# A change to a kernel

A Trainium2 kernel in Tile. Each change is traced through the code before it is run; then its result is given, and at the end why.

## The inputs

From the reference program:

~~~python
D_MODEL = 1024
BATCH = 1
SEQ = 512
DEPTH = 2
GRID_W = 64
CTX_LEN = 256
N_BRANCH = 4
BRANCH_W = 512
HY_CH = 512
HY_ORDER = 2
HY_BANDS = 16
HY_EMB = 1 + 2 * HY_BANDS
HY_FFN = 64
HY_MIN_DECAY = 3.07
HY_MAX_DECAY = 15.35
GA_HEADS = 4
GA_KV = 2
GA_HD = 128
ML_HEADS = 4
ML_HD = 128
ML_CHUNK = 64
ML_GATES = 2 * 2 * ML_HEADS
WA_HEADS = 8
WA_KV = 2
WA_HD = 64
WINDOW = 128
Q_BLOCK = 128
ROPE_BASE = 10000.0
D_FF = 4 * D_MODEL
EPS = 1e-6
NEG_INF = -1e30
HY_COLS = 3 * HY_CH
GA_COLS = (GA_HEADS + 2 * GA_KV) * GA_HD
ML_COLS = 4 * ML_HEADS * ML_HD + ML_GATES
WA_COLS = (WA_HEADS + 2 * WA_KV) * WA_HD
GATE_COLS = N_BRANCH * D_MODEL
N_IN = HY_COLS + GA_COLS + ML_COLS + WA_COLS + GATE_COLS
kernel_name = "hybrid_parallel_gated_diffusion_block"
_first_inputs = setup_inputs
_narrow_inputs = setup_inputs
~~~

The reference program's inputs, by name, type and shape:

~~~text
x: float32 [1, 512, 1024]
c: float32 [1, 1024]
ctx: float32 [1, 256, 1024]
c_ctx: float32 [1024]
w_mod: float32 [2, 1024, 6144]
b_mod: float32 [2, 6144]
ln1_g: float32 [2, 1024]
ln2_g: float32 [2, 1024]
w_in: float32 [2, 1024, 9488]
hy_conv_w: float32 [2, 3, 1536]
hy_conv_b: float32 [2, 1536]
hy_pe_w1: float32 [2, 33, 64]
hy_pe_b1: float32 [2, 64]
hy_freq: float32 [2, 2, 64]
hy_pe_w2: float32 [2, 64, 64]
hy_pe_b2: float32 [2, 64]
hy_pe_w3: float32 [2, 64, 2048]
hy_decay: float32 [2, 2048]
hy_skip: float32 [2, 2, 512]
ga_q_g: float32 [2, 128]
ga_k_g: float32 [2, 128]
ml_conv_w: float32 [2, 3, 1024]
ml_conv_b: float32 [2, 1024]
ml_gate_b: float32 [2, 16]
ml_norm_g: float32 [2, 512]
wa_sink: float32 [2, 8]
w_up: float32 [2, 4, 512, 1024]
w_out: float32 [2, 1024, 1024]
mlp_w1: float32 [2, 1024, 4096]
mlp_b1: float32 [2, 4096]
mlp_w2: float32 [2, 4096, 1024]
mlp_b2: float32 [2, 1024]
final_g: float32 [1024]
~~~

## The kernel

This version passes the check below. Parts that the changes do not touch are left out, as marked.

~~~python
import itertools
import math
from collections import deque
from contextlib import ExitStack
import numpy as np
import concourse.bass as bass
import concourse.tile as tile
from concourse import mybir
from concourse._compat import with_exitstack
F32 = mybir.dt.float32
F32R = mybir.dt.float32r
I32 = mybir.dt.int32
AF = mybir.ActivationFunctionType
ALU = mybir.AluOpType
AX = mybir.AxisListType
PSUM = bass.MemoryType.PSUM
DRAM = bass.MemoryType.DRAM
P = 128
D = 1024
KD = D // P
SEQ = 512
CTX = 256
TOT = SEQ + CTX
DEPTH = 2
EPS = 1e-6
NEG = -1e30
HY0, GA0, ML0, WA0, GT0 = 0, 1536, 2560, 4624, 5392
LAT = (0, SEQ)
CTXS = (SEQ, CTX)
NT, NS = 17, 8
LEAD = 7.0
PACE = {"hy0": 6, "hy1": 0}
WT = {"wa1": 4.0, "wa2": 1.2, "waq": 6.0, "wak": 3.0, "gap": 5.0, "gaq": 2.0, "ga1": 4.0, "ga2": 1.4, "gas": 6.0,
     "mla": 5.0, "mlb": 3.5, "mlc": 1.7, "mld": 4.0, "mlh": 5.0, "ml1": 1.0, "ml2": 5.0, "ml3": 2.5, "hy1": 3.0, "hy2": 1.6, "hy3": 4.5, "hy4": 5.0, "hy5": 3.0,
     "sp1": 3.0, "sp2": 2.5, "sp3": 1.2, "sp4": 0.5, "eager": 1, "hold": 0.5, "lr": 7.0, "ns": 2.5, "nm": 3.0}
MAGIC = 12582912.0
class Unit:
    def __init__(self, lab, body, pre=None, kind=None, end=False, after=0.0):
        self.lab, self.body, self.pre, self.kind, self.end, self.after = lab, body, pre, kind, end, after
        self.loaded = False
VROWS = [
# ... lines 42 to 45 left out
def host_constants():
# ... lines 47 to 50 left out
    c["mask_w"] = np.where(np.abs(s - rel) <= P, 0.0, NEG).astype(f4)
    pos = np.arange(SEQ)
    row, col = (pos // 64).astype(f4), (pos % 64).astype(f4)
    for nm, hd in (("ga", 128), ("wa", 64)):
        q = hd // 4
        inv = (np.float32(10000.0) ** (-np.arange(q, dtype=f4) / f4(q))).astype(f4)
        cos, sin = np.zeros((P, SEQ), f4), np.zeros((P, SEQ), f4)
        for p in range(P):
            d = p % hd
# ... lines 60 to 63 left out
    for n in (SEQ, CTX):
        N = 2 * n
# ... lines 66 to 87 left out
def hybrid_block(ctx: ExitStack, tc: tile.TileContext, I, C, out, dbg=None, stop=None):
    nc = tc.nc
    dbg = dbg or {}
    cp = ctx.enter_context(tc.tile_pool(name="const", bufs=1))
    hp = ctx.enter_context(tc.tile_pool(name="hpool", bufs=1))
    rp = ctx.enter_context(tc.tile_pool(name="raw", bufs=4))
    wp = ctx.enter_context(tc.tile_pool(name="wsplit", bufs=6))
    sp = ctx.enter_context(tc.tile_pool(name="slots", bufs=1))
    tp = ctx.enter_context(tc.tile_pool(name="tiny", bufs=18))
    pp = ctx.enter_context(tc.tile_pool(name="psum", bufs=1, space=PSUM))
    dp = ctx.enter_context(tc.tile_pool(name="scratch", bufs=1, space=DRAM))
    cnt, ph, clk, last, busy = [0], ["pre"], [0.0], [None], [False]
    def uid(s):
        cnt[0] += 1
        return f"{ph[0]}__{s}_{cnt[0]}"
    def slot(dt=F32, name="s"):
        return sp.tile([P, TOT], dt, tag="t", name=uid(name), bufs=NT)
    def big(dt=F32, name="s"):
        return sp.tile([P, 1024], dt, tag="s", name=uid(name), bufs=NS)
    def tiny(w, name="t"):
        return tp.tile([P, w], F32, tag=f"t{w}", name=uid(name))
    def p2():
        return pp.tile([P, 1024], F32, tag="p2", name=uid("p2"), bufs=2)
    def p1():
        return pp.tile([P, 512], F32, tag="p1", name=uid("p1"), bufs=2)
    def pf1():
        return pp.tile([P, 512], F32, tag="m", name=uid("m"), bufs=2)
    def yslot():
        return sp.tile([P, TOT], F32R, tag="y", name=uid("y"), bufs=8)
    def fslot(name):
        return sp.tile([P, TOT], F32, tag="y", name=uid(name), bufs=8)
    def gslot():
        return sp.tile([P, TOT], F32, tag="g", name=uid("g"), bufs=4)
    def acc_tile(segs, filler=False):
        if filler:
            return [(t0, n, pf1()[:, :n]) for t0, n in segs]
        w, t = span(segs), p2()
        return [(w.start, w.stop - w.start, t[:, w])]
    def dram(shape, name):
        return dp.tile(shape, F32, tag=name, name=name)
    def dump(name, ap, dst=None):
        if name in dbg:
            nc.sync.dma_start(dbg[name] if dst is None else dst(dbg[name]), ap)
    def const(name, shape, src=None, dt=F32, eng=None):
        t = cp.tile(shape, dt, tag=name, name=name)
        if src is not None:
            (eng or nc.sync).dma_start(t, src)
        return t
    def ts(o, i, a, b, op0, op1=None, eng=None):
        if op1 is None:
            (eng or nc.vector).tensor_scalar(o, i, a, None, op0)
        else:
            (eng or nc.vector).tensor_scalar(o, i, a, b, op0, op1)
    def tt(o, a, b, op, eng=None):
        (eng or nc.vector).tensor_tensor(o, a, b, op)
    def stt(o, a, s, b, op0, op1):
        nc.vector.scalar_tensor_tensor(o, a, s, b, op0, op1)
    def act(o, i, f, bias=0.0, scale=1.0, accum=None):
        if accum is None:
            nc.scalar.activation(o, i, f, bias=bias, scale=scale)
        else:
            nc.scalar.activation(o, i, f, bias=bias, scale=scale, accum_out=accum)
    def low(H, L, src, heng=None, leng=None):
        if heng is nc.vector:
            nc.vector.tensor_copy(H, src)
        else:
            nc.scalar.copy(H, src)
        tt(L, src, H.bitcast(F32), ALU.subtract, eng=leng)
    def after(ins, prev):
        if prev is not None:
            tc.add_manual_dep(ins.ins, prev.ins.name, mybir.DependencyInfo(
                mybir.DependencyClass.NoSync, mybir.DependencyReason.DATA), reason="order")
    def in_order(ins, cost):
        after(ins, last[0])
        last[0] = ins
        clk[0] += cost
    def mm(ps, a, b, start, stop_, pos=None):
        n = int(np.prod(ps.shape[1:]))
        if a.dtype == F32R:
            cost = n * (0.43e-3 if n >= 256 else 1.7e-3)
        else:
            cost = max(n * 1.7e-3, 0.214)
        if pos is None:
            in_order(nc.tensor.matmul(ps, lhsT=a, rhs=b, start=start, stop=stop_), cost)
        else:
            in_order(nc.tensor.matmul(ps, lhsT=a, rhs=b, start=start, stop=stop_, tile_position=pos),
                     cost * ps.shape[0] / P)
    def mm3(ps, a, b, start, stop_):
        mm(ps, a[0], b[0], start, False)
        mm(ps, a[0], b[1], False, False)
        mm(ps, a[1], b[0], False, stop_)
    def tr(o, i):
        n = i.partition_size() if hasattr(i, "partition_size") else i.shape[0]
        in_order(nc.tensor.transpose(o, i, ident[:n, :n]), 0.109)
# ... lines 182 to 193 left out
    accd = dram([KD, P, TOT], "accd")
    rowd = [dram([8, 776], f"rowd{l}") for l in range(DEPTH)]
    spec = {}
    for l, n in ((0, SEQ), (0, CTX), (1, SEQ)):
        spec[l, n] = dram([2, 4, n // P, 2, P, P], f"spec{l}_{n}")
    vbase, r0 = {}, 0
    for nm, cnt_ in VROWS:
# ... lines 201 to 203 left out
    EARLY = 56
    def load_vectors(l):
        vt = cp.tile([P, 256], F32, tag=f"vec{l}", name=f"vec{l}")
        raw = []
        def loads(early, eng):
            if not raw:
                raw.extend([slot(name="vraw"), slot(name="vraw")])
                nc.gpsimd.memset(raw[1][:, :P], 0.0)
            for nm, k in VROWS:
# ... lines 213 to 220 left out
                o = 0
                while o < k:
                    m = min(k - o, P - (b + o) % P)
                    ins = eng.dma_start(raw[(b + o) // P][(b + o) % P : (b + o) % P + m, :P], src[o : o + m, :])
                    if not early:
                        after(ins, newest[0])
                    o += m
        def turn(early):
            ps = p1()
            if early:
                tr(ps[:, 0:EARLY], raw[0][0:EARLY, :P])
                nc.vector.tensor_copy(vt[:, 0:EARLY], ps[:, 0:EARLY])
                return
            for j in range(2):
                tr(ps[:, j * P : (j + 1) * P], raw[j][:, :P])
            nc.vector.tensor_copy(vt[:, EARLY:256], ps[:, EARLY:256])
        return vt, loads, turn
    def vcol(vt, nm, i=0):
        b = vbase[nm] + i
        return vt[:, b : b + 1]
    def rawtile():
        return rp.tile([P, 512], F32, tag="raw", name=uid("raw"))
    def whalf():
        return [wp.tile([P, 512], F32R, tag=f"w{x}", name=uid(f"w{x}")).rearrange("p (k n) -> p k n", k=4) for x in "HL"]
    newest = [None]
    def load(src):
        raw = rawtile().rearrange("p (k n) -> p k n", k=4)
        if callable(src):
            src(raw)
        else:
            newest[0] = nc.sync.dma_start(raw, src.rearrange("(k p) n -> p k n", p=P))
        H, L = whalf()
        low(H, L, raw, leng=nc.gpsimd)
        return H, L
    def wcols(src, x):
        return src[512 * x : 512 * x + 512]
    def proj(ps, halves, mov):
        last_ = len(halves) - 1
        for x, half in enumerate(halves):
            if half is None:
                continue
            H, L = half
            for t0, n, ap in ps:
                for a, c in [(t0, n)] if n <= 512 else [(t0, 512), (t0 + 512, n - 512)]:
                    for k in range(4):
                        bH, bL = mov(4 * x + k)
                        mm3(ap[:, a - t0 : a - t0 + c], (H[:, k, :], L[:, k, :]), (bH[:, a : a + c], bL[:, a : a + c]),
                            x == 0 and k == 0, x == last_ and k == 3)
                    yield 0.0
    def now(g):
        for lat in g:
            clk[0] += lat or 0.0
    def span(segs):
        a = min(s[0] for s in segs)
        b = max(s[0] + s[1] for s in segs)
        return slice(a, b)
    def rsqrt_cols(o, src, n, scale=1.0):
        a, y, t = tiny(8, "ra"), tiny(8, "ry"), tiny(8, "rt")
        A, Y, T = a[:, :n], y[:, :n], t[:, :n]
        ts(A, src, scale, EPS, ALU.mult, ALU.add)
        ts(Y.bitcast(I32), A.bitcast(I32), -0.5, float(0x5F3759DF), ALU.mult, ALU.add)
        ts(A, A, -0.5, None, ALU.mult)
        for i in range(3):
            tt(T, Y, Y, ALU.mult)
            tt(T, T, A, ALU.mult)
            stt(o if i == 2 else Y, T, 1.5, Y, ALU.add, ALU.mult)
    def bcast_cols(ps, cols, n):
        for j in range(n):
            mm(ps[:, j * P : (j + 1) * P], cols[:, j : j + 1].to_broadcast([P, P]), ident, True, True)
# ... lines 290 to 294 left out
    def silu_c():
        act(cc[0:16, 128:256], cc[0:16, :P], AF.Silu)
    def turn_c():
        pcc = p1()
        tr(pcc[:, 0:16], cc[0:16, 128:256])
        nc.vector.tensor_copy(scp[:, :, 0:2], pcc[:, 0:16].rearrange("p (v k) -> p k v", v=2))
    sinks = [const(f"sink{l}", [P, 16]) for l in range(DEPTH)]
    for l in range(DEPTH):
        nc.sync.dma_start(sinks[l][:, 0:8], I["wa_sink"][l : l + 1, :].partition_broadcast(P))
    modT = [const(f"modT{l}", [P, 48, 2]) for l in range(DEPTH)]
    def mod_finish(l, vt, j, ev):
        pm = pf1()
        for b in range(4):
            tr(pm[:, b * P : (b + 1) * P], ev[:, b * P : (b + 1) * P])
        bb = vbase["b_mod"] + 4 * j
        s4 = tiny(8, "s4").rearrange("p (b v) -> p b v", b=4)
        nc.vector.tensor_reduce(s4, pm.rearrange("p (b g v) -> p b v g", b=4, g=4)[:, :, 0:2, :], AX.X, ALU.add)
        tt(modT[l][:, 4 * j : 4 * j + 4, :], s4, vt[:, bb : bb + 4].unsqueeze(2).to_broadcast([P, 4, 2]), ALU.add)
    def mod_block(l, vt, j):
        S = {}
        def pre(b, x):
            def f():
                S[b, x] = rawtile().rearrange("p (k n) -> p k n", k=4)
                c0 = j * 512 + b * P
                nc.sync.dma_start(S[b, x], I["w_mod"][l][512 * x : 512 * x + 512, c0 : c0 + P].rearrange("(k p) n -> p k n", p=P))
            return f
        def body(b, x):
            if x == 0:
                S["ps"] = pf1()
                if b == 0:
                    S["ev"] = gslot()
            ps, rv = S["ps"], S.pop((b, x))
            for g in range(4):
                mm(ps[32 * g : 32 * g + 32, 0:P], scp[:, 4 * x + g, :], rv[:, g, :], x == 0, x == 1, pos=(0, 32 * g))
            if x:
                nc.scalar.copy(S["ev"][:, b * P : (b + 1) * P], ps[:, 0:P])
            return
            yield
        def finish():
            mod_finish(l, vt, j, S["ev"])
            return
            yield
# ... lines 337 to 339 left out
    def mod_scale(l, vt, which, gname):
        t = cp.tile([P, KD, 2], F32, tag=f"msc{l}{which}", name=f"msc{l}_{which}")
        g = vt[:, vbase[gname] : vbase[gname] + KD].unsqueeze(2).to_broadcast([P, KD, 2])
        stt(t, modT[l][:, which * 8 : which * 8 + 8, :], 1.0, g, ALU.add, ALU.mult)
        return t
    def rms_stat(xs, segs, got, by_seg=False):
        w = span(segs)
        a = slot(name="ssq")
        if by_seg:
            order = [(k, slice(t0, t0 + n)) for t0, n in segs for k in range(KD)]
        else:
            order = [(k, w) for k in range(KD - 1)] + [(KD - 1, slice(t0, t0 + n)) for t0, n in segs]
        for k, q in order:
            if k == 0:
                act(a[:, q], xs[0][:, q], AF.Square)
            else:
                s2 = slot(name="sq")
                act(s2[:, q], xs[k][:, q], AF.Square)
                tt(a[:, q], a[:, q], s2[:, q], ALU.add, eng=nc.gpsimd if k % 3 == 0 and not by_seg else None)
        yield 8.0
        ps, pb, r = p1(), p2(), tiny(8, "r")
        for t0, n in segs:
            for j in range(t0 // P, (t0 + n) // P):
                mm(ps[:, j : j + 1], a[:, j * P : (j + 1) * P], inv_d, True, True)
            js = slice(t0 // P, (t0 + n) // P)
            rsqrt_cols(r[:, js], ps[:, js], js.stop - js.start)
        yield WT["ns"]
        bcast_cols(pb, r, w.stop // P)
        got.append(pb)
    def norm_mod(xs, segs, pb, sc, sh, hH, hL):
        w = span(segs)
        pc = slot(name="rs")
        tail = {}
        def turn(e, ins):
            after(ins, tail.get(e))
            tail[e] = ins
        A, V, G = nc.scalar, nc.vector, nc.gpsimd
        for x in range(2):
            for t0, n in segs:
                q, v = slice(t0, t0 + n), 0 if t0 == 0 else 1
                ks = range(4 * x, 4 * x + 4)
                T = {}
                col = lambda m, k: m[:, k, v : v + 1]
                for k in ks:
                    T[k] = slot(name="nt")
                def first(k):
                    if k % 4 == 3:
                        turn("P", G.tensor_tensor(T[k][:, q], xs[k][:, q], pc[:, q], ALU.mult))
                    else:
                        turn("V", V.scalar_tensor_tensor(T[k][:, q], xs[k][:, q], col(sc, k), pb[:, q], ALU.mult, ALU.mult))
                def second(k):
                    t, H, L = T[k][:, q], hH[:, k, q], hL[:, k, q]
                    if k % 4 == 3:
                        turn("A", A.activation(t, t, AF.Identity, bias=col(sh, k), scale=col(sc, k)))
                        turn("A", A.copy(H, t))
                        turn("P", G.tensor_tensor(L, t, H.bitcast(F32), ALU.subtract))
                    else:
                        turn("A", A.activation(H, t, AF.Identity, bias=col(sh, k)))
                        turn("V", V.scalar_tensor_tensor(L, t, col(sh, k), H.bitcast(F32), ALU.add, ALU.subtract))
                if x == 0:
                    turn("A", A.copy(pc[:, q], pb[:, q]))
                first(4 * x + 3)
                first(4 * x)
                first(4 * x + 1)
                second(4 * x)
                first(4 * x + 2)
                second(4 * x + 1)
                second(4 * x + 2)
                second(4 * x + 3)
        yield WT["nm"]
    def conv3(u, ps, w0, w1, w2, b):
        cuts = []
        for t0, n, ap in ps:
            cuts += [(t0, n, ap)] if n <= 512 else [(t0, 512, ap[:, :512]), (t0 + 512, n - 512, ap[:, 512:])]
        for t0, n, ap in cuts:
            e = t0 + n
            act(u[:, t0:e], ap, AF.Identity, bias=b, scale=w1)
            stt(u[:, t0 + 1 : e], ap[:, : n - 1], w0, u[:, t0 + 1 : e], ALU.mult, ALU.add)
            stt(u[:, t0 : e - 1], ap[:, 1:], w2, u[:, t0 : e - 1], ALU.mult, ALU.add)
    rs_t, ntn = {}, {}
    def sine(o, src, b, fr, n):
        a, r = fslot(name="sa"), fslot(name="sr")
        A, R = a[0:64, :n], r[0:64, :n]
        ts(A, src, b, fr, ALU.add, ALU.mult)
        ts(R, A, 1.0 / (2 * math.pi), MAGIC, ALU.mult, ALU.add)
        ts(R, R, MAGIC, None, ALU.subtract)
        c1 = 6.28125
        c2 = float(np.float32(2 * math.pi - c1))
        stt(A, R, -c1, A, ALU.mult, ALU.add)
        stt(A, R, -c2, A, ALU.mult, ALU.add)
        ts(A, A, 3.1415925, -3.1415925, ALU.min, ALU.max)
        return nc.scalar.activation(o, A, AF.Sin, bias=0.0, scale=1.0)
    def filter_hidden(l, n, eng):
        zt, mw = fslot(name="zt"), fslot(name="mw")
        eng.dma_start(zt[0:33, :n], C[f"zt{n}"])
        eng.dma_start(mw[0:33, 0:64], I["hy_pe_w1"][l])
        eng.dma_start(mw[0:64, 64:128], I["hy_pe_w2"][l])
        cols = tiny(8, "fcol")
        for j, src in enumerate((I["hy_pe_b1"][l], I["hy_pe_b2"][l], I["hy_freq"][l, 0], I["hy_freq"][l, 1])):
            eng.dma_start(cols[0:64, j : j + 1], src.rearrange("(p o) -> p o", o=1))
        yield 5.0
        ps = pf1()
        mm(ps[0:64, :n], mw[0:33, 0:64], zt[0:33, :n], True, True)
        h1 = fslot(name="h1")
        sine(h1[0:64, :n], ps[0:64, :n], cols[0:64, 0:1], cols[0:64, 2:3], n)
        yield 6.0
        ps = pf1()
        mm(ps[0:64, :n], mw[0:64, 64:128], h1[0:64, :n], True, True)
        h2, h2s = fslot(name="h2"), yslot()
        sine(h2[0:64, :n], ps[0:64, :n], cols[0:64, 1:2], cols[0:64, 3:4], n)
        sines[l, n] = nc.scalar.copy(h2s[0:64, :n], h2[0:64, :n])
        tt(h2s[64:128, :n], h2[0:64, :n], h2s[0:64, :n].bitcast(F32), ALU.subtract)
        hidden[l, n] = h2s
        yield 8.0
    hidden, sines = {}, {}
    def spectrum_inputs(l, n):
        kt = n // P
        tabs = []
        for nm in ("fc", "fs"):
            t = big(name=nm)
            tv = t[:, : kt * n // 2].rearrange("p (k n) -> p k n", k=kt)
            nc.sync.dma_start(tv, C[f"{nm}{n}"].rearrange("(k p) n -> p k n", p=P))
            tabs.append(tv)
        rs = rs_t[l, n] = const(f"rs{l}_{n}", [P, 8])
        if n not in ntn:
            ntn[n] = const(f"ntn{n}", [P, n // P], C[f"ntn{n}"])
        def fetch(o, hf):
            dec, w3 = fslot(name="dec"), fslot(name="w3")
            for d in range(2):
                c0 = (o * 2 + d) * 512 + hf * 256
                dst = slice(d * 256, d * 256 + 256)
                nc.sync.dma_start(dec[:, dst], I["hy_decay"][l : l + 1, c0 : c0 + 256].partition_broadcast(P))
                for x in range(2):
                    nc.sync.dma_start(w3[64 * x : 64 * x + 64, dst], I["hy_pe_w3"][l][:, c0 : c0 + 256])
            return dec, w3
        parts = [(o, hf) for o in range(2) for hf in range(2)]
        return tabs, rs, parts, fetch, fetch(*parts[0])
    def filter_spectrum(l, n, inputs):
        kt, nb = n // P, n // 256
        h2, sd = hidden[l, n], spec[l, n]
        tabs, rs, parts, fetch, ahead = inputs
        for i, (o, hf) in enumerate(parts):
            dec, w3 = ahead
            ins = nc.scalar.activation(dec[:, :512], dec[:, :512], AF.Abs, bias=0.0, scale=1.0)
            if i == 0:
                after(ins, sines[l, n])
            wHH, wL = yslot(), yslot()
            nc.scalar.copy(wHH[:, :512], w3[:, :512])
# ... lines 488 to 518 left out
                            mm(pe[:, par * 256 : par * 256 + 256], tabs[ri][:, k, b * P : (b + 1) * P],
                               abs_[k // 2][:, (k % 2) * 512 + ri * 256 : (k % 2) * 512 + ri * 256 + 256], k == ks[0], k == ks[-1])
                    od, kk = fslot(name="od"), fslot(name="kk")
                    nc.scalar.copy(od[:, :256], pe[:, 256:512])
                    tt(kk[:, 0:256], pe[:, 0:256], od[:, :256], ALU.add)
                    tt(kk[:, 256:512], pe[:, 0:256], od[:, :256], ALU.subtract)
                    for m in range(2):
                        nc.sync.dma_start(sd[o, hf * 2 : hf * 2 + 2, m * nb + b, ri, :, :].rearrange("c p n -> p c n"),
                                          kk[:, m * 256 : m * 256 + 256].rearrange("p (c n) -> p c n", c=2))
                    if (ri * nb + b) % 2:
                        yield WT["sp3"]
            tt(acc[:, 0:256], acc[:, 0:256], acc[:, 256:512], ALU.add)
            pc = pf1()
            for c in range(2):
                mm(pc[:, c : c + 1], acc[:, c * P : (c + 1) * P], ones, True, True)
            r0 = o * 4 + hf * 2
            rsqrt_cols(rs[:, r0 : r0 + 2], pc[:, 0:2], 2)
            yield WT["sp4"]
    def filters(l, ns):
        for n in ns:
            wait = filter_hidden(l, n, nc.scalar if l == 0 and n == SEQ else nc.sync)
            next(wait)
            yield 0.0
            inputs = spectrum_inputs(l, n)
            yield 9.0
            yield from wait
            yield from filter_spectrum(l, n, inputs)
    def hview(hH, hL):
        return lambda k: (hH[:, k, :], hL[:, k, :])
    def intake(l, specs, mov):
        def weights(col, segs, permute, use):
            w = I["w_in"][l][:, col : col + P]
            return [load((lambda raw, x=x: permute(raw, x)) if permute else wcols(w, x)) for x in range(2)]
        while busy[0]:
            yield 0.4
        busy[0] = True
        ahead = weights(*specs[0])
        yield LEAD
        for i, (col, segs, permute, use) in enumerate(specs):
            W = ahead
            if i + 1 < len(specs):
                ahead = weights(*specs[i + 1])
            ps = acc_tile(segs)
            yield from proj(ps, W, mov)
            use(ps)
        busy[0] = False
    def evac(dst, ps, f=None):
        for t0, n, ap in ps:
            (f or nc.scalar.copy)(dst[:, t0 : t0 + n], ap)
    def tokens_major(v, segs):
        dst = p2()
        for t0, n in segs:
            for j in range(t0 // P, (t0 + n) // P):
                tr(dst[:, j * P : (j + 1) * P], v[:, j * P : (j + 1) * P])
        return dst
    def window_branch(l, vt, mov, segs, ymk, late):
# ... lines 575 to 580 left out
        def rope(ps, sg):
            s, sw = slot(name="wr"), slot(name="wsw")
            evac(s, ps)
            if LAT in sg:
                for b in range(8):
                    o = (b ^ 1) * 16
                    nc.sync.dma_start(sw[b * 16 : b * 16 + 16, 0:512], s[o : o + 16, 0:512])
            return s, sw
        def rope2(s, sw, sg):
            q = span(sg)
            if LAT in sg:
                tt(sw[:, 0:512], sw[:, 0:512], sin[:, 0:512], ALU.mult, eng=nc.gpsimd)
                tt(s[:, 0:512], s[:, 0:512], cos[:, 0:512], ALU.mult)
                tt(s[:, 0:512], s[:, 0:512], sw[:, 0:512], ALU.add)
            return s
        half = lambda r: slice(64 * r, 64 * r + 64)
        def stack_q(s, sg):
            q = span(sg)
            X = [slot(F32R, "wqX") for _ in range(2)]
            for r in range(2):
                a, b = half(r), half(1 - r)
                nc.scalar.copy(X[r][a, q], s[a, q])
                tt(X[r][b, q], s[a, q], X[r][a, q].bitcast(F32), ALU.subtract)
            return X
        def stack_k(s):
            HH, L = [slot(F32R, "wkH") for _ in range(2)], slot(F32R, "wkL")
            for r in range(2):
                a, b = half(r), half(1 - r)
                nc.scalar.copy(HH[r][a, :TOT], s[a, :TOT])
                nc.vector.tensor_copy(HH[r][b, :TOT], s[a, :TOT])
                tt(L[a, :TOT], s[a, :TOT], HH[r][a, :TOT].bitcast(F32), ALU.subtract)
            return HH, L
        full = [LAT, CTXS]
        nblk = 6 if CTXS in segs else 4
        K, Q, Y, PY = {}, {}, {}, {}
        def query(j):
            def perm(raw, x):
                for r in range(2):
                    c0 = WA0 + (j + 4 * r) * 64
                    nc.sync.dma_start(raw[:, :, r * 64 : r * 64 + 64],
                                      wcols(I["w_in"][l][:, c0 : c0 + 64], x).rearrange("(k p) n -> p k n", p=P))
            def use(ps):
                Q[j] = rope(ps, segs)
            return 0, segs, perm, use
        def use_k(ps):
            K[0] = rope(ps, full)
        vs = slot(name="vT")
        yield from intake(l, [(WA0 + 640, full, None, lambda ps: evac(vs, ps)), (WA0 + 512, full, None, use_k), query(0)], mov)
        ts(sink[:, 8:16], sink[:, 0:8], 8.0, None, ALU.mult)
        late()
        pt = tokens_major(vs, full)
        V = slot(name="wV")
# ... lines 633 to 639 left out
        def next_query(j):
            yield from intake(l, [query(j)], mov)
            yield WT["waq"]
            Q[j] = stack_q(rope2(*Q[j], segs), segs)
        def step(j, i, r):
                    X = Q[j][r]
# ... lines 646 to 649 left out
                    if i < 4:
                        k0, k1 = max(0, (i - 1) * P), min(SEQ, (i + 2) * P)
                    else:
                        k0, k1 = 0, 0
# ... lines 654 to 661 left out
                    else:
                        c0 = 0
                    mm(ss[:, c0 : c0 + 256], X[:, tq], kHH[r][:, SEQ:TOT], True, False)
                    mm(ss[:, c0 : c0 + 256], X[rr, tq], kL[rr, SEQ:TOT], False, True)
                    st = tiny(8, "wst")
                    pr = slot(name="wp")
# ... lines 668 to 691 left out
                    PT = slot(name="wpt")
# ... lines 693 to 696 left out
                    yield WT["wa2"]
                    if i == 0 and r == 0:
                        Y[j] = ymk(j)
                    if r == 0:
# ... lines 701 to 715 left out
    def global_branch(l, vt, mov, segs, ymk):
# ... lines 717 to 721 left out
        def take(ps, nm, lat=True):
            s, sq, sw = slot(name="gr"), slot(name="gsq"), slot(name="gsw")
            evac(s, ps, lambda d, a: act(d, a, AF.Identity, scale=vcol(vt, nm)))
            if lat:
                for b in range(4):
                    o = (b ^ 1) * 32
                    nc.sync.dma_start(sw[b * 32 : b * 32 + 32, 0:512], s[o : o + 32, 0:512])
            evac(sq, ps, lambda d, a: act(d, a, AF.Square))
            return s, sq, sw
        def prep(s, sq, sw, sg, normed):
# ... lines 732 to 751 left out
            H, L = slot(F32R, "gqH"), slot(F32R, "gqL")
# ... lines 753 to 755 left out
        K, Q, Y = {}, {}, {}
        def key(kv):
            def use_k(ps):
                K[kv] = take(ps, "ga_k_g")
            def use_v(ps):
                V = slot(name="vT")
                evac(V, ps)
                K[kv] += (V,)
            return [(GA0 + 512 + kv * P, full, None, use_k), (GA0 + 768 + kv * P, full, None, use_v)]
        def query(h):
            def use(ps):
                Q[h] = take(ps, "ga_q_g")
            return GA0 + h * P, segs, None, use
        def rows(kv, h):
            yield from intake(l, (key(kv) if kv is not None else []) + [query(h)], mov)
            if kv is not None:
                s, sq, sw, v = K[kv]
                pt = tokens_major(v, full)
                V = slot(name="gV")
                nc.vector.tensor_copy(V[:, :TOT], pt[:, :TOT])
                kH, kL, _ = yield from prep(s, sq, sw, full, True)
                K[kv] = kH, kL, V
            else:
                yield WT["gaq"]
            Q[h] = yield from prep(*Q[h], segs, False)
        def step(h, i):
# ... lines 782 to 802 left out
            PT = big(name="gpt")
# ... lines 804 to 823 left out
    def mlstm_branch(l, vt, mov, segs, ymk):
# ... lines 825 to 828 left out
        raw = rawtile()
        nc.sync.dma_start(raw[:, :128].rearrange("p (k n) -> p k n", k=KD),
                          I["w_in"][l][:, ML0 + 2048 : ML0 + 2064].rearrange("(k p) n -> p k n", p=P))
        W = []
        for x in range(2):
            H, L = (t.rearrange("p k n -> p (k n)") for t in whalf())
# ... lines 835 to 846 left out
        G = slot(name="mG")
        evac(G, pg, lambda d, a: ts(d, a, gb[:, 0:1], None, ALU.add))
        def silu_conv(ps, ci, sg):
            u, o = slot(name="mu"), slot(name="mq")
            conv3(u, ps, vcol(vt, "ml_conv_w", ci), vcol(vt, "ml_conv_w", 8 + ci),
                  vcol(vt, "ml_conv_w", 16 + ci), vcol(vt, "ml_conv_b", ci))
            q = span(sg)
            th = slot(name="mth")
            act(th[:, q], u[:, q], AF.Tanh, scale=0.5)
            stt(o[:, q], th[:, q], 1.0, u[:, q], ALU.add, ALU.mult)
            return o
# ... lines 858 to 860 left out
        S = {}
        def head(h):
            T = {}
            def use(nm, f):
                def g(ps):
                    T[nm] = f(ps)
                return g
            def take_v(ps):
                v = slot(name="vT")
                evac(v, ps)
                return v
# ... lines 872 to 877 left out
            V = big(name="mV")
# ... lines 879 to 883 left out
        def columns():
# ... lines 885 to 898 left out
            B, A, M = slot(name="mB"), slot(name="mA"), slot(name="mM")
# ... lines 900 to 921 left out
            R = big(name="mR")
# ... lines 923 to 941 left out
        def mix(h):
# ... lines 943 to 962 left out
            for d in range(2):
                cidx = 32 * d + h
                MB, MD = big(name="MB"), slot(name="MD")
# ... lines 966 to 1065 left out
    def hyena_branch(l, vt, mov, segs, ymk, near_end):
        tabs = {}
        for n in (SEQ, CTX) if CTXS in segs else (SEQ,):
            kt, nb = n // 256, n // P
            fw = [big(name="dft") for _ in range(2)] if n == SEQ else None
            t = big(name="dft") if n == CTX else None
            tv = []
            for j, nm in enumerate(("ap", "am", "tp", "tm")):
                k = kt if j < 2 else nb
                c = n if j < 2 else n // 2
                if n == SEQ:
                    b_ = big(name="dft") if j >= 2 else fw[j]
                    v = b_.rearrange("p (k n) -> p k n", k=k)
# ... lines 1079 to 1084 left out
        U = {}
        def inputs(ct):
            U[ct] = [slot(name="hu") for _ in range(3)]
            def spec_(g):
                ci = g * 4 + ct
                return (HY0 + ci * P, segs, None,
                        lambda ps: conv3(U[ct][g], ps, vcol(vt, "hy_conv_w", ci), vcol(vt, "hy_conv_w", 12 + ci),
                                         vcol(vt, "hy_conv_w", 24 + ci), vcol(vt, "hy_conv_b", ci)))
            yield from intake(l, [spec_(g) for g in range(3)], mov)
        def conv(ct, o, t0, n):
# ... lines 1095 to 1097 left out
            tv = tabs[n]
            kk = big(name="spec")
            kv_ = kk[:, : nb * 256].rearrange("p (b r c) -> p b r c", b=nb, r=2)
            nc.sync.dma_start(kk[:, : nb * 256].rearrange("p (b c) -> p b c", c=P),
                              spec[l, n][o, ct].rearrange("b r p c -> p (b r) c"))
            if ct == 3 and o and t0 == segs[-1][0]:
                near_end()
            pm = slot(name="pm")
            a, b_ = y[:, t0 : t0 + half], y[:, t0 + half : t0 + n][:, ::-1]
# ... lines 1107 to 1115 left out
            X = big(name="X")
# ... lines 1117 to 1145 left out
            stt(yf[:, :n], y[:, q], vcol(vt, "hy_skip", o * 4 + ct), yf[:, :n], ALU.mult, ALU.add)
            tt(y[:, q], yf[:, :n], u[1 + o][:, q], ALU.mult, eng=None if ct == 3 and o else nc.gpsimd)
        def mix(ct):
            for o in range(2):
                yield from pipe([conv(ct, o, t0, n) for t0, n in segs])
                if ct < 3 or o == 0:
                    yield WT["hy4"]
            ymk(ct)(None, U[ct][0], nc.gpsimd if ct < 3 else None)
        done = set()
        def lane(cts):
            for ct in cts:
                while len(U.get(ct, ())) < 4:
                    yield 0.3
                yield from mix(ct)
                done.add(ct)
        def feed():
            for ct in range(1, 4):
                while ct == 3 and 0 not in done:
                    yield 0.3
                yield from inputs(ct)
                yield WT["hy5"]
                U[ct].append(None)
# ... lines 1168 to 1176 left out
    def ymaker(l, n, segs):
        yd = dram([4, 2, P, TOT], f"yd{l}_{n}")
        w = span(segs)
        def mk(j):
            H, L = slot(F32R, "yH"), slot(F32R, "yL")
            def put(seg=None, src=None, leng=None):
                if src is not None:
                    q = w if seg is None else slice(seg[0], seg[0] + seg[1])
                    src = src[:, w] if seg is None else src[:, : seg[1]]
                    low(H[:, q], L[:, q], src, leng=leng)
                if seg is None and n == 0 and j == 3:
                    kept[l] = [H, L]
                    dump(f"ya{l}", H[:, w].bitcast(F32), lambda d: d[j][:, w])
                elif seg is None:
                    for x, t in enumerate((H, L)):
                        nc.sync.dma_start(yd[j, x][:, w], t[:, w].bitcast(F32))
                    dump(f"y{'abcd'[n]}{l}", H[:, w].bitcast(F32), lambda d: d[j][:, w])
            return put
        return yd, mk
    def gate_units(l, n, m, mov, segs, put, after=0.0):
        W, T = {}, {}
        src = I["w_in"][l][:, GT0 + n * D + m * P : GT0 + n * D + (m + 1) * P]
        def pre(x):
            def f():
                W[x] = load(wcols(src, x))
            return f
        def body(x):
            if x == 0:
                T["ps"] = acc_tile(segs, True)
            yield from proj(T["ps"], [None] * x + [W.pop(x)] + [None] * (1 - x), mov)
            if x:
                put(T["ps"])
        return [Unit(f"gt{l}", body(x), pre(x), "w", end=x == 1, after=after) for x in range(2)]
    def pipe(gens, depth=2):
        it, live, more = iter(gens), [], True
        while True:
            while more and len(live) < depth:
                g = next(it, None)
                if g is None:
                    more = False
                else:
                    live.append([g, clk[0]])
            if not live:
                return
            e = next((e for e in live if e[1] <= clk[0] + 1e-6), None)
# ... lines 1222 to 1231 left out
    def prefetch():
        for q, kind in ((jobs, "w"), (mods, "r")):
            n = 1 if cur[0] is not None and cur[0].kind == kind else 0
            for u in itertools.islice(q, 6):
                if u.pre is None:
                    continue
                if n >= 2 or not u.loaded and u.after > clk[0] + 1e-6:
                    break
                if not u.loaded:
                    ph[0] = u.lab
                    u.pre()
                    u.loaded, u.after = True, clk[0] + (LEAD if kind == "w" else WT["lr"])
                n += 1
    def queues():
        if cur[2] is not None:
            return [cur[2]] if cur[2] else []
        return [q for q in (side, mods, jobs) if q]
    def next_fill():
        if cur[0] is not None:
            return cur[1]
        return min([q[0].after for q in queues()] + [1e9])
    def fill_step():
        mine, t = ph[0], clk[0] + 1e-6
        if cur[0] is None:
            prefetch()
            ph[0] = mine
            q = next((q for q in queues() if q[0].after <= t and (q[0].loaded or not q[0].pre)), None)
            if q is None or q is jobs and cur[2] is None and side and side[0].after <= t + WT["hold"]:
                return False
            cur[0], cur[1] = q.popleft(), 0.0
# ... lines 1262 to 1272 left out
        return True
    def run(lab, gen, pace=0):
        ready, i = clk[0], 0
        while True:
            if ready <= clk[0] + 1e-6:
                if WT["eager"] and cur[0] is None and cur[2] is None and side and side[0].after <= clk[0]:
                    fill_step()
                ph[0] = lab
                try:
                    ready = next(gen) + clk[0]
                except StopIteration:
                    return
                i += 1
                if pace and i % pace == 0:
                    fill_step()
            elif not fill_step():
                clk[0] = min(ready, max(next_fill(), clk[0] + 0.05))
    def drain():
        while cur[0] is not None or jobs or side or mods:
            if not fill_step():
                clk[0] = max(next_fill(), clk[0] + 0.05)
    def side_steps(lab, g):
        def one(u):
            lat = next(g, None)
            if lat is not None:
                side.appendleft(Unit(lab, None, end=True, after=clk[0] + lat))
                side[0].body = one(side[0])
            return
            yield
        u = Unit(lab, None, end=True)
        u.body = one(u)
        side.append(u)
    def up_weights(l, n, m):
        src = I["w_up"][l, n][:, m * P : (m + 1) * P]
        def perm(raw):
            for r in range(2):
                nc.sync.dma_start(raw[64 * r : 64 * r + 64],
                                  src[256 * r : 256 * r + 256, :].rearrange("(k p) n -> p k n", p=64))
        return load(perm if n == 3 else src)
    def y_load(yd, w, tile_, nt=4):
        ys = []
        for j in range(nt):
            t = [tile_() for _ in range(2)]
            for x in range(2):
                nc.sync.dma_start(t[x][:, w].bitcast(F32), yd[j, x][:, w])
            ys.append(t)
        return ys
    def merge_units(l, n, mov, segs, yd, gd=None, first=False):
        w = span(segs)
        T = {}
        after = clk[0] + 6.0
        def tanh_to(m):
            def put(ps):
                T["g", m] = gslot()
                evac(T["g", m], ps, lambda d, a: act(d, a, AF.Tanh, scale=0.5))
            return put
        def pre(m):
            def f():
                if m == 0:
                    T["y"] = y_load(yd, w, yslot)
                T["w", m] = up_weights(l, n, m)
                if gd is not None:
                    sg = gslot()
                    nc.sync.dma_start(sg[:, w], gd[m][:, w])
                    act(sg[:, w], sg[:, w], AF.Tanh, scale=0.5)
                    T["g", m] = sg
                if not first:
                    T["a", m] = gslot()
                    nc.sync.dma_start(T["a", m][:, w], accd[m][:, w])
            return f
        def body(m):
            pu = acc_tile(segs, True)
            yield from proj(pu, [T.pop(("w", m))], lambda k: T["y"][k])
            sg = T.pop(("g", m))
            for t0, c, ap in pu:
                stt(sg[:, t0 : t0 + c], sg[:, t0 : t0 + c], 1.0, ap, ALU.add, ALU.mult)
            if not first:
                ac = T.pop(("a", m))
                tt(ac[:, w], sg[:, w], ac[:, w], ALU.add, eng=nc.gpsimd)
                sg = ac
            nc.sync.dma_start(accd[m][:, w], sg[:, w])
# ... lines 1354 to 1359 left out
    def last_merge(l, n, gd, segs, yd, out_):
# ... lines 1361 to 1365 left out
        def part(ps, W, ks):
            for t0, c, ap in ps:
                for a, b in [(t0, c)] if c <= 512 else [(t0, 512), (t0 + 512, c - 512)]:
                    for k in ks:
                        mm3(ap[:, a - t0 : a - t0 + b], (W[0][:, k, :], W[1][:, k, :]),
                            tuple(y[:, a : a + b] for y in ys[k]), k == 0, k == 3)
                    yield 0.0
        head = []
        for m in range(KD):
# ... lines 1375 to 1391 left out
            H, L = yslot(), big(F32R, "mL")
            low(H[:, w], L[:, w], ac[:, w])
            out_.append((H, L))
    def residual(x, ps, g, k):
        for t0, n, ap in ps:
            for a, b, v in ((0, SEQ, 0), (SEQ, TOT, 1)):
                a, b = max(a, t0), min(b, t0 + n)
                if a < b:
                    stt(x[:, a:b], ap[:, a - t0 : b - t0], g[:, k, v : v + 1], x[:, a:b], ALU.mult, ALU.add)
    def out_proj(l, mov, segs):
        xs = []
        w = span(segs)
        for k in range(KD):
            x = slot(name="x")
            nc.sync.dma_start(x[:, w], xd[k][:, w])
            W = [load(wcols(I["w_out"][l][:, k * P : (k + 1) * P], h)) for h in range(2)]
            ps = acc_tile(segs)
            now(proj(ps, W, lambda i: mov[i]))
            residual(x, ps, modT[l][:, 16:24, :], k)
            xs.append(x)
            if k == KD - 2:
                prefetch()
                ph[0] = f"out{l}"
        return xs
    def mlp(l, vt, xs, mov, segs, near_end):
        w = span(segs)
        g2 = modT[l][:, 40:48, :]
        gb = const(f"g2b{l}", [P, 16])
        gbv = gb.rearrange("p (k v) -> p k v", v=2)
        tt(gbv, g2, vt[:, vbase["mlp_b2"] : vbase["mlp_b2"] + KD].unsqueeze(2).to_broadcast([P, KD, 2]), ALU.mult)
        def up(c):
            a = []
            for j in range(4):
                f = c * 4 + j
                ps = acc_tile(segs)
                W = [load(wcols(I["mlp_w1"][l][:, f * P : (f + 1) * P], h)) for h in range(2)]
                yield from proj(ps, W, mov)
                r, q = slot(name="mr"), slot(name="mq")
                evac(r, ps, lambda d, a: act(d, a, AF.Relu, bias=vcol(vt, "mlp_b1", f)))
                tt(q[:, w], r[:, w], r[:, w], ALU.mult, eng=nc.gpsimd)
                H, L = yslot(), big(F32R, "aL")
                low(H[:, w], L[:, w], q[:, w])
                a.append((H, L))
            return a
        def down(c, a):
            for m in range(KD):
                if c == 7 and m == 6:
                    near_end()
                ps = acc_tile(segs)
                W = load(I["mlp_w2"][l][c * 512 : (c + 1) * 512, m * P : (m + 1) * P])
                yield from proj(ps, [W], lambda k: a[k])
                if c == 0:
                    for t0, n in segs:
                        v = 0 if t0 == 0 else 1
                        q = slice(t0, t0 + n)
                        ts(xs[m][:, q], xs[m][:, q], gbv[:, m, v : v + 1], None, ALU.add)
                residual(xs[m], ps, g2, m)
        prev = None
        for c in range(8):
            a = yield from up(c)
            if prev is not None:
                yield from down(c - 1, prev)
            prev = a
        yield from down(7, prev)
    full = [LAT, CTXS]
    vts = {}
    xs = [slot(name="x") for _ in range(KD)]
    toks, pbs = [], []
    silu_c()
    side_steps("spec0", filters(0, (SEQ, CTX)))
    fill_step()
    for j in range(6):
# ... lines 1464 to 1470 left out
    stage = [hp.tile([P, KD * TOT], F32, tag=t, name=uid("stage")).rearrange("p (u n) -> p u n", n=512) for t in ("hH", "hL")]
# ... lines 1472 to 1487 left out
    def turn_x():
        for pr in range(3):
            yield max(0.0, 9.0 + 3.0 * pr - clk[0])
            for half in range(2):
                ps = p2()
                for kk in range(4):
                    k = half * 4 + kk
                    for j in range(2):
                        tr(ps[:, kk * 256 + j * P : kk * 256 + (j + 1) * P], toks[2 * pr + j][:, k * P : (k + 1) * P])
                for kk in range(4):
                    (nc.scalar.copy if kk % 2 else nc.vector.tensor_copy)(
                        xs[half * 4 + kk][:, pr * 256 : pr * 256 + 256], ps[:, kk * 256 : kk * 256 + 256])
    def stat_x():
        yield from turn_x()
        yield from rms_stat(xs, full, pbs, by_seg=True)
    def early_mod():
        turn_c()
        yield max(0.0, 22.0 - clk[0])
        vturn(True)
        for j in range(4):
            yield max(0.0, 23.0 + 5.9 * j - clk[0])
            ps = pf1()
            for k in range(KD):
                g = k % 4
                mm(ps[32 * g : 32 * g + 32, :], scp[:, k, :], early[8 * j + k], k < 4, k >= 4, pos=(0, 32 * g))
            ev = gslot()
            nc.scalar.copy(ev[:, 0:512], ps)
            yield 1.0
            mod_finish(0, vts[0], j, ev)
    def spill(xs, w):
        for k in range(KD):
            after(nc.sync.dma_start(xd[k][:, w], xs[k][:, w]), newest[0])
    def mod_units(l, js):
        blocks = [mod_block(l, vts[l], j) for j in js]
        us = list(blocks[0][0])
        for a, b in zip(blocks, blocks[1:] + [None]):
            if b is not None:
                us += b[0]
            us.append(a[1])
        return us
    run("mod0", pipe([stat_x(), early_mod()]))
    for l in range(DEPTH):
        segs = full if l < DEPTH - 1 else [LAT]
        w = span(segs)
        vt = vts[l]
        if l:
            side_steps(f"spec{l}", filters(l, (SEQ,)))
        sc1 = mod_scale(l, vt, 1, "ln1_g")
        hH = hp.tile([P, KD, TOT], F32R, tag="hH", name=uid("hH"))
        hL = hp.tile([P, KD, TOT], F32R, tag="hL", name=uid("hL"))
        if l:
            run(f"norm{l}", rms_stat(xs, full, pbs))
        run(f"norm{l}", norm_mod(xs, full, pbs[-1], sc1, modT[l][:, 0:8, :], hH, hL))
        if l + 1 < DEPTH:
            vts[l + 1], vloads, vturn1 = load_vectors(l + 1)
        mov = hview(hH, hL)
        for k in range(KD):
            if f"h{l}" in dbg:
                dump(f"h{l}", hH[:, k, :].bitcast(F32), lambda d, k=k: d[k])
        def late():
            spill(xs, w)
            if l == 0:
                vloads0(False, nc.sync)
        gd = {n: dram([KD, P, TOT], f"gate{l}_{n}") for n in (2, 0)}
        def store_to(n, m):
            def put(ps):
                sg = gslot()
                evac(sg, ps)
                nc.sync.dma_start(gd[n][m][:, w], sg[:, w])
            return put
        if l == 0:
            mods.extend(mod_units(l, range(4, 12)))
        for n in (2, 0):
            for m in range(KD):
                jobs.extend(gate_units(l, n, m, mov, segs, store_to(n, m)))
        yds = {}
        for n, lab, branch in ((3, "wa", window_branch), (1, "ga", global_branch), (2, "ml", mlstm_branch),
# ... lines 1565 to 1567 left out
            if n == 3:
                extra = [late]
            elif n == 0:
                merge = last_merge(l, 0, gd[0], segs, yds[0], res)
                extra = [lambda: next(merge)]
            run(f"{lab}{l}", branch(l, vt, mov, segs, mk, *extra), pace=PACE.get(f"{lab}{l}", 0))
            if n == 3 and l == 0:
                vturn(False)
            if n == 2 and l == 0:
                vloads(True, nc.sync)
                vloads(False, nc.sync)
            if n == 0 and l == 0:
                vturn1(True)
                vturn1(False)
            while n == 3 and side:
                if not fill_step():
                    clk[0] = max(next_fill(), clk[0] + 0.05)
            if n:
                jobs.extend(merge_units(l, n, mov, segs, yds[n], gd.get(n), first=n == 3))
        drain()
        sc2 = mod_scale(l, vt, 4, "ln2_g")
        run(f"mg0x{l}", merge)
        ts(modT[l][:, 16:24, :], modT[l][:, 16:24, :], 0.5, None, ALU.mult)
        ph[0] = f"out{l}"
        if l + 1 < DEPTH:
            mods.extend(mod_units(l + 1, range(4)))
        xs = out_proj(l, res, segs)
        for k in range(KD):
            dump(f"xm{l}", xs[k][:, w], lambda d, k=k: d[k][:, w])
        hH = hp.tile([P, KD, TOT], F32R, tag="hH", name=uid("hH"))
        hL = hp.tile([P, KD, TOT], F32R, tag="hL", name=uid("hL"))
        run(f"nrm2x{l}", rms_stat(xs, segs, pbs))
        run(f"nrm2x{l}", norm_mod(xs, segs, pbs[-1], sc2, modT[l][:, 24:32, :], hH, hL))
        def next_mods():
            mine = ph[0]
            if l + 1 < DEPTH:
                drain()
                mods.extend(mod_units(l + 1, range(4, 12)))
                prefetch()
            ph[0] = mine
        run(f"mlp{l}", mlp(l, vt, xs, hview(hH, hL), segs, next_mods), pace=10)
        for k in range(KD):
            dump(f"xo{l}", xs[k][:, w], lambda d, k=k: d[k][:, w])
    ph[0] = "fin"
    fg = slot(name="fg")
    nc.sync.dma_start(fg[0:8, :P], I["final_g"].rearrange("(k p) -> k p", p=P))
    pf = p1()
    tr(pf[:, 0:8], fg[0:8, :P])
    fgc = tiny(8, "fgc")
    nc.vector.tensor_copy(fgc, pf[:, 0:8])
    run("fin", rms_stat(xs, [LAT], pbs))
    pb = pbs[-1]
    for k in range(KD):
        stt(xs[k][:, :SEQ], xs[k][:, :SEQ], fgc[:, k : k + 1], pb[:, :SEQ], ALU.mult, ALU.mult)
    for j in range(4):
        ps = p2()
        for k in range(KD):
            tr(ps[:, k * P : (k + 1) * P], xs[k][:, j * P : (j + 1) * P])
        o = big(name="o")
        if j % 2:
            nc.scalar.copy(o, ps)
        else:
            nc.vector.tensor_copy(o, ps)
        nc.sync.dma_start(out[0][j * P : (j + 1) * P, :], o)
_INS = ["x", "c", "ctx", "c_ctx", "w_mod", "b_mod", "ln1_g", "ln2_g", "w_in", "hy_conv_w", "hy_conv_b",
# ... lines 1633 to 1635 left out
def kernel(**inputs):
# ... lines 1637 to 1640 left out
    def add(dst, name, key, a):
        a = np.ascontiguousarray(a)
        arrays[key] = a
        dst[name] = nc.dram_tensor(key, a.shape, mybir.dt.from_np(a.dtype), kind="ExternalInput").ap()
# ... lines 1645 to 1648 left out
    out = nc.dram_tensor("out_0_dram", (1, SEQ, D), F32, kind="ExternalOutput").ap()
# ... lines 1650 to 1654 left out
~~~

## The check

Each version is built for the chip and then run in the instruction-level simulator with its race detector on. The run must end, and the outputs must be finite and agree with the reference within bounds. A version can fail by a data race, a semaphore race, a deadlock, NaN or inf, wrong values, a read of memory that it has not written, or a refusal by the build. The simulator fills memory that was never written with NaN and refuses most reads of bytes that still belong to an earlier tile. Tile gives a tile its slot at its first write; tiles of one tag take their slots in the order in which the code first writes them, while other ready work may be reordered; a deadlock over slots is found when the kernel is built. The race detector takes semaphore waits and drains, with what follows from them, as order. Queue order serves between TensorE's matmuls and transposes, except in the row-tile case below; on another engine it does not order a compute instruction's write after an earlier compute instruction's read, whatever the distance. It also counts as data races, when nothing orders them, two engines on one PSUM bank and 32-partition quadrant, reads included; two matmuls from different row tiles of one tiling mode into one bank and quadrant; and two Pool instructions in which different Q7 cores both read or both write the same 16 partitions, the cores being counted from each operand's start partition. A wait on an engine's compute instruction covers its earlier compute instructions. Most reads of SBUF or PSUM bytes last written under another tensor's name are refused, padding included.

## Change 1, to the kernel above

~~~diff
--- before.py
+++ after.py
@@ -1435,8 +1435,8 @@
             return a
         def down(c, a):
             for m in range(KD):
-                if c == 7 and m == 6:
-                    near_end()
+                if c == 7 and m in (1, 6):
+                    near_end(m == 6)
                 ps = acc_tile(segs)
                 W = load(I["mlp_w2"][l][c * 512 : (c + 1) * 512, m * P : (m + 1) * P])
                 yield from proj(ps, [W], lambda k: a[k])
@@ -1530,8 +1530,6 @@
         segs = full if l < DEPTH - 1 else [LAT]
         w = span(segs)
         vt = vts[l]
-        if l:
-            side_steps(f"spec{l}", filters(l, (SEQ,)))
         sc1 = mod_scale(l, vt, 1, "ln1_g")
         hH = hp.tile([P, KD, TOT], F32R, tag="hH", name=uid("hH"))
         hL = hp.tile([P, KD, TOT], F32R, tag="hL", name=uid("hL"))
@@ -1598,14 +1596,16 @@
         hL = hp.tile([P, KD, TOT], F32R, tag="hL", name=uid("hL"))
         run(f"nrm2x{l}", rms_stat(xs, segs, pbs))
         run(f"nrm2x{l}", norm_mod(xs, segs, pbs[-1], sc2, modT[l][:, 24:32, :], hH, hL))
-        def next_mods():
+        def next_layer(late):
             mine = ph[0]
-            if l + 1 < DEPTH:
+            if l + 1 < DEPTH and not late:
                 drain()
+                side_steps(f"spec{l + 1}", filters(l + 1, (SEQ,)))
+            elif l + 1 < DEPTH:
                 mods.extend(mod_units(l + 1, range(4, 12)))
                 prefetch()
             ph[0] = mine
-        run(f"mlp{l}", mlp(l, vt, xs, hview(hH, hL), segs, next_mods), pace=10)
+        run(f"mlp{l}", mlp(l, vt, xs, hview(hH, hL), segs, next_layer), pace=10)
         for k in range(KD):
             dump(f"xo{l}", xs[k][:, w], lambda d, k=k: d[k][:, w])
     ph[0] = "fin"
~~~

### Trace

**Step 1. The hunks.**
- Hunk 1: `down` calls `near_end` at c == 7 for m = 1 and m = 6, passing False and then True.
- Hunk 2: the `side_steps(f"spec{l}", filters(l, (SEQ,)))` at the head of layer 1 is removed.
- Hunk 3: `next_mods` becomes `next_layer(late)`. The early call drains, then queues `filters(1, (SEQ,))`. The late call queues the mod blocks and prefetches.
- The moved work touches tag "y" (bufs=8), tag "s" (bufs=8), PSUM tag "m", `rs1_512`, `hidden` and DRAM `spec1_512`.

**Step 2. The names and arguments.** `near_end(m == 6)` reaches only `next_layer(late)`. `hyena_branch` has its own parameter and calls it with no argument, so it is unaffected. At l = 0 the False call runs `drain()` and `side_steps("spec1", ...)`. The True call takes the `elif`. At l = 1 neither condition holds. `spec[1, SEQ]` is allocated at setup, and layer 0 used `spec[0, ...]`, another DRAM tile. Is anything missing for layer 1's hyena? The filters are still queued once, and `while n == 3 and side` still empties them. Nothing is lost here.

**Step 3. When the filter pieces are issued.** `run` with `WT["eager"]` = 1 calls `fill_step()` before each `next(gen)` once `side[0].after <= clk[0]` and both `cur[0]` and `cur[2]` are None. `side_steps` re-queues with `after=clk[0] + lat`. Part of `fill_step` is left out. The printed part pops the side unit, and its body `one` performs a single `next(g)`.

Layer 0 has segs (0,512),(512,256). `acc_tile` gives one 768-column range, and `proj` cuts it into 512 + 256 with one yield after each. The cost per m is 12·512·0.43e-3 = 2.64 plus 12·256·0.43e-3 = 1.32, which is 3.96 in all. With the clock at 0 when m = 1 begins:
- 2.64: the first side step runs. `filter_hidden` writes zt and mw. `next(wait)` discards the 5.0, and `yield 0.0` follows.
- 3.96: `spectrum_inputs` runs, including `fetch(*parts[0])`, which writes dec and w3. The 9.0 yield makes the next step due at 12.96.
- m = 2 ends at 7.92 and m = 3 at 11.88. The first part of m = 4 ends at 14.52.
- 14.52: hidden matmul 1 and the first `sine` are issued. The matmul costs 512·1.7e-3 = 0.87, so the clock is 15.39. `yield 6.0` makes the next step due at 21.39.
- m = 4 ends at 16.71 and m = 5 at 20.67. The first part of m = 6 ends at 23.31.
- 23.31: hidden matmul 2 is issued, before the second part of m = 6 and before all of m = 7.

The late call at 20.67 adds mod blocks whose loads carry `WT["lr"]` = 7.0. They are not due before 27.67, and `queues()` puts side ahead of them anyway. The pace-10 fills can only find the side unit once it is due.

**Step 4. Tag "y" on entry.** In `up`, `H, L = yslot(), big(F32R, "aL")` gives each chunk four y tiles. When `up(7)` is over, chunks 6 and 7 hold 4 + 4. `down(6)` reads the last of chunk 6, so those four come free. Chunk 7's four are `a`. `proj(ps, [W], lambda k: a[k])` reads all of a[0..3] for every m up to 7. From m = 1 onward the filters therefore have 8 − 4 = 4 slots until the last matmuls of m = 7 finish. `drain()` finishes queued units but cannot release `a`. Earlier tiles, such as `res` from the last merge, were consumed by `out_proj`.

**Step 5. First writes of the filter's y tiles, by hand.** Both `fslot` and `yslot` use `tag="y"`.
- zt takes free slot 1 and mw takes slot 2.
- dec takes slot 3 and w3 takes slot 4. They are first written before the sine tiles, as the code order demands. Held: a×4, zt, mw, dec, w3 = 8.
- Matmul 1, `mm(ps[0:64, :n], mw[0:33, 0:64], zt[0:33, :n], ...)`, is zt's last reader, so zt releases one slot.
- `ts(A, src, b, fr, ...)` first writes sa, which takes that slot. Held: a×4, mw, dec, w3, sa = 8.
- `ts(R, A, 1.0 / (2 * math.pi), MAGIC, ...)` first writes sr. No slot is free.

Which holder can let go?
- mw is read again by hidden matmul 2 (`mw[0:64, 64:128]`).
- dec and w3 are read only in `filter_spectrum`, after `yield from wait`.
- sa is read by the remaining sine steps, which need sr.
- That leaves only `a`.

**Step 6. Can `a` be released first?** The scheduler may move other ready work, so the order on TensorE decides. Every `mm` passes through `in_order`, which adds `after(ins, last[0])`, so each TensorE instruction is held behind the previous one in trace order. By Step 3 the second half of m = 6 and all of m = 7 come after hidden matmul 2 in that chain. Hidden matmul 2 reads h1. h1 is written by the `AF.Sin` activation at the end of `sine`, which needs R and hence sr. The cycle is:
- sr waits for a slot of `a`;
- `a` waits for the m = 7 matmuls;
- those wait behind hidden matmul 2 in the chain;
- hidden matmul 2 waits for h1, and h1 waits for sr.

h1 itself would need yet another slot. Letting other work run ahead does not help, since the chain edge is explicit.

**Step 7. Does the timing estimate matter?** To escape, hidden matmul 2 would have to follow all of m = 7, at about 27.7 plus the filter's own 0.87, against its issue at 23.31. Three further yields of the MLP generator (after m = 6's second part and after both parts of m = 7) lie beyond 23.31. The due time of 21.39 is met before them with room to spare. In the earlier placement, at the head of layer 1, the MLP's `a` tiles were already past their last use in program order. Their matmuls stood ahead of the filter's in the chain, so the eight slots could all be recovered. That difference accounts for the earlier version's success.

**Step 8. The remaining places.** In tag "s", `a` holds four aL tiles and the tables take two, so six of eight are held at that point. PSUM tag "m" has two buffers, and the hidden matmuls use one at a time. Part of `filter_spectrum` is left out, so its further use is not counted. `ntn[512]` is already made, and `rs1_512` is a single const tile. The mod prefetch at m = 6 is unchanged in kind. No new unordered access is seen.

**Step 9. Forecast.** The cycle over tag "y" is fixed by printed lines and is found while slots are assigned, before any value is computed. Left-out parts of `fill_step` are the only reservation. The forecast is a deadlock found by the build.

Verdict before the run: it deadlocks (chance of passing: 5 in 100).

### Result

The version deadlocked.

~~~text
DeadlockException: Deadlock detected!
Tile mod1__raw_3114_17734 (needed by I-17735, InstDMACopy from kernel.py::319) is waiting for a slot of tag 'raw' of pool 'raw' (bufs=4); all of that tag's slots are held by mod1__raw_3066_17547, mod1__raw_3067_17549, mod1__raw_3094_17668, mod1__raw_3095_17675.
Tile spec1__sr_3061_17492 (needed by I-17494, InstTensorScalarPtr from kernel.py::140) is waiting for a slot of tag 'y' of pool 'slots' (bufs=8); all of that tag's slots are held by mlp0__y_2951_16776, mlp0__y_2962_16845, mlp0__y_2974_16921, mlp0__y_2985_16990, spec1__dec_3044_17393, spec1__mw_3040_17367, spec1__sa_3060_17491, spec1__w3_3045_17394.
If the tiles on a line above must be live at the same time, raise bufs= for their tag or give some of them another tag.
  line 1650, in kernel: with tile.TileContext(nc, schedule_with_timeline_sim=True) as tc:
~~~

## Trying a fix

Steps 5 and 6 found it: `spec1__sr_3061` lacks a "y" slot beside four `mlp0__y` tiles, dec, mw, sa and w3. The "raw" line likely follows, its matmuls queued behind. A repair must free two slots before hidden matmul 2; fetching dec and w3 later does.

~~~diff
--- before.py
+++ after.py
@@ -474,5 +474,5 @@
             return dec, w3
         parts = [(o, hf) for o in range(2) for hf in range(2)]
-        return tabs, rs, parts, fetch, fetch(*parts[0])
+        return tabs, rs, parts, fetch
     def filter_spectrum(l, n, inputs):
         kt, nb = n // P, n // 256
@@ -542,6 +542,9 @@
             inputs = spectrum_inputs(l, n)
             yield 9.0
-            yield from wait
-            yield from filter_spectrum(l, n, inputs)
+            yield next(wait)
+            lat = next(wait)
+            ahead = inputs[3](*inputs[2][0])
+            yield lat
+            yield from filter_spectrum(l, n, inputs + (ahead,))
     def hview(hH, hL):
         return lambda k: (hH[:, k, :], hL[:, k, :])
~~~

Up to hidden matmul 2 the filter now holds at most mw, sa, sr and h1, exactly the four slots beside `a`. The second sine reuses them, and dec and w3 follow h2s without needing `a`. The spectrum is due near 32.2, after m = 7 ends near 29.5. The left-out parts of `fill_step` and the later fetch in layer 0 remain as risks, as does mod work on "raw" and "m". Chance of passing: 80 in 100.

The patched version passed the check.

The pass confirms that the deadlock is gone; the patched version was not run on a chip. The patch cures the fault and keeps the early call. "must free two slots" is false: one is enough. So is "exactly the four slots": `h1` can take the slot of `sr`, so the peak beside `a` is three. It gives up fetching `dec` and `w3` ahead of the sines, in layer 0 too; limiting the delay to `l > 0` is another place.

## Why change 1 failed

The rule is the check's: a tile gets its slot at its first write, tiles of one tag are first written in code order, and a slot comes back after its holder's last use. The chain that closes the cycle is in `in_order`. Before the change the filters began at the head of layer 1, with all of the MLP's matmuls ahead of theirs in that chain, so every MLP slot could come free without them.

On a chip. The build stops while the instructions are being ordered, so no program exists and nothing reaches a chip.

The trace in hindsight. The forecast was right. Step 5 decided it, and step 6 closes the cycle through `in_order`. The times recount as written: 2.64, 3.96, 14.52, 21.39, 23.31. Step 3's remark on the pace fills also holds. In layer 0 the MLP generator yields 256 times, the last tenth yield is number 250, after m = 4, and so no pace fill follows the m = 6 call, although a loaded mod unit is eligible from 27.67 and m = 7 ends at 29.46. One remark in step 6 is wrong: `h1` would not need yet another slot, since the last read of `sr` comes before the first write of `h1`. The cycle is untouched, because `sr` itself never gets a slot. Step 8 did not foresee the second blocked tag, `raw`. The patched version leaves the mod work as it was and passes, which agrees with reading that line as a consequence. The reservation about unseen parts of `fill_step` is settled as far as the outcome goes; the exact issue times are not printed by the message.

To carry over. When side work is moved earlier into a phase that still holds slots of the same tag, count the holders at each first write, and follow any explicit engine order chain from the work that would free them.
